# A change to a kernel

A Trainium2 kernel in raw Bass. Each change is traced through the code before it is run; then its result is given, and at the end why.

## The inputs

From the reference program:

~~~python
D_MODEL = 1024
BATCH = 1
SEQ = 1024
DEPTH = 2
D_PLE = 256
N_MIXERS = 2
GDN_HEADS = 8
GDN_DK = 128
GDN_DV = 128
GDN_CONV = 4
GDN_CHUNK = 64
GDN_QK = GDN_HEADS * GDN_DK
GDN_V = GDN_HEADS * GDN_DV
GDN_IN = 2 * GDN_QK + 2 * GDN_V + 2 * GDN_HEADS
FOX_HEADS = 16
FOX_DH = 64
FOX_BLOCK = 128
FOX_W = FOX_HEADS * FOX_DH
FOX_IN = 4 * FOX_W + FOX_HEADS
N_GDN = (DEPTH + 1) // 2
N_FOX = DEPTH // 2
DN_ALPHA = (2 * DEPTH) ** 0.25
DN_BETA = (8 * DEPTH) ** -0.25
LN_EPS = 1e-5
RMS_EPS = 1e-6
kernel_name = 'hybrid_gdn_fox_deepnorm_ple'
F32 = jnp.float32
_drawn_inputs = setup_inputs
def setup_inputs(seed: int = 0) -> dict:
    key = jax.random.key(seed)
    ks = jax.random.split(key, 20)
    nrm = jax.random.normal
    x = nrm(ks[0], (BATCH, SEQ, D_MODEL), F32)
    p = nrm(ks[1], (DEPTH, BATCH, SEQ, D_PLE), F32)
    ln_g = 1.0 + 0.02 * nrm(ks[2], (DEPTH, D_MODEL), F32)
    ln_b = 0.02 * nrm(ks[3], (DEPTH, D_MODEL), F32)
    ple_w_gate = nrm(ks[4], (DEPTH, D_MODEL, D_MODEL), F32) * D_MODEL ** -0.5
    ple_w_proj = nrm(ks[5], (DEPTH, D_PLE, D_MODEL), F32) * D_PLE ** -0.5
    gdn_w_in = nrm(ks[6], (N_GDN, D_MODEL, GDN_IN), F32) * D_MODEL ** -0.5
    gdn_conv_w = nrm(ks[7], (N_GDN, GDN_CONV, 2 * GDN_QK + GDN_V), F32) * GDN_CONV ** -0.5
    gdn_a_log = jnp.log(jax.random.uniform(ks[8], (N_GDN, GDN_HEADS), F32, 1.0, 16.0))
    dt = jnp.exp(jax.random.uniform(ks[9], (N_GDN, GDN_HEADS), F32, np.log(1e-3), np.log(1e-1)))
    gdn_dt_bias = dt + jnp.log(-jnp.expm1(-dt))
    gdn_norm_g = 1.0 + 0.02 * nrm(ks[10], (N_GDN, GDN_DV), F32)
    gdn_w_out = nrm(ks[11], (N_GDN, GDN_V, D_MODEL), F32) * (GDN_V ** -0.5) * DN_BETA
    fox_w_in = nrm(ks[12], (N_FOX, D_MODEL, FOX_IN), F32) * D_MODEL ** -0.5
    fox_b_f = jax.random.uniform(ks[13], (N_FOX, FOX_HEADS), F32, 1.0, 5.0)
    fox_q_norm_g = 1.0 + 0.02 * nrm(ks[14], (N_FOX, FOX_DH), F32)
    fox_k_norm_g = 1.0 + 0.02 * nrm(ks[15], (N_FOX, FOX_DH), F32)
    fox_w_out = nrm(ks[16], (N_FOX, FOX_W, D_MODEL), F32) * (FOX_W ** -0.5) * DN_BETA
    return {'x': x, 'p': p, 'ln_g': ln_g, 'ln_b': ln_b, 'ple_w_gate': ple_w_gate,
            'ple_w_proj': ple_w_proj, 'gdn_w_in': gdn_w_in, 'gdn_conv_w': gdn_conv_w,
            'gdn_a_log': gdn_a_log, 'gdn_dt_bias': gdn_dt_bias, 'gdn_norm_g': gdn_norm_g,
            'gdn_w_out': gdn_w_out, 'fox_w_in': fox_w_in, 'fox_b_f': fox_b_f,
            'fox_q_norm_g': fox_q_norm_g, 'fox_k_norm_g': fox_k_norm_g, 'fox_w_out': fox_w_out}
def setup_inputs(seed=0):
    import zlib
    import numpy as np
    out = dict(_drawn_inputs(seed))
    spreads = {}
    factors = {'gdn_norm_g': 8.0, 'fox_q_norm_g': 8.0, 'fox_k_norm_g': 8.0}
    for name, (base, spread) in spreads.items():
        noise = np.random.default_rng([zlib.crc32(name.encode()), seed]).standard_normal(out[name].shape)
        drawn = base * np.exp(spread * noise) if base else spread * noise
        out[name] = __import__('jax').numpy.asarray(drawn.astype(out[name].dtype))
    for name, factor in factors.items():
        out[name] = (out[name] * factor).astype(out[name].dtype)
    return out
~~~

## The kernel

This version passes the check below. Parts that the changes do not touch are left out, as marked.

~~~python
import numpy as np
from contextlib import ExitStack
import concourse.bass as bass
from concourse import mybir
F32 = mybir.dt.float32
F32R = mybir.dt.float32r
ALU = mybir.AluOpType
ACT = mybir.ActivationFunctionType
P = 128
D = 1024
T = 1024
KT = D // P
NT = T // P
HALF = 512
H = 8
DK = 128
# ... lines 17 to 27 left out
    def sb(self, name, shape, dtype=F32):
        return self.enter_context(self.nc.sbuf_tensor(f"{self.name}_{name}", shape, dtype))
    def ps(self, name, shape):
        return self.enter_context(self.nc.psum_tensor(f"{self.name}_{name}", shape, F32))
    def sem(self, name):
        self.semaphores.append(self.nc.alloc_semaphore(f"{self.name}_{name}"))
        return self.semaphores[-1]
# ... lines 35 to 37 left out
class Step:
    def __init__(self, engine, own):
        self.engine, self.own, self.value = engine, own, {}
    def __call__(self, instruction, signal=None):
        sem = self.own if signal is None else signal
# ... lines 43 to 45 left out
def constants_program(pool, step, c):
    def select(ap, compare, fill, base, pattern, multiplier):
        step(pool.affine_select(out=ap, in_=ap, compare_op=compare, fill=fill, base=base,
                                pattern=pattern, channel_multiplier=multiplier))
# ... lines 50 to 59 left out
    view = c["odd_below"][:].rearrange("p (n two) -> p n two", two=2)[:, :, 0]
    step(pool.affine_select(out=view, in_=view, compare_op=ALU.not_equal, fill=-1.0, base=-1,
                            pattern=[[-2, P // 2]], channel_multiplier=1))
    for level in range(LEVELS):
# ... lines 64 to 73 left out
def transpose_input(nc, x, c, xh, xl, w_gate, gates, g_rows_dram):
    with Phase(nc, "in") as ph:
        sb, ps, sem = ph.sb, ph.ps, ph.sem
# ... lines 77 to 83 left out
        g_rows = sb("g_rows", [NT * H, P])
# ... lines 85 to 90 left out
        rows = ps("rows", [P, HALF])
# ... lines 92 to 104 left out
        def _(sp):
            for t in range(NT):
# ... lines 107 to 109 left out
                if t == 1:
                    sp.dma_start(ab_raw[:], w_gate["ab"].rearrange("(k p) n -> p k n", p=P)).then_inc(small_loaded, 16)
                    sp.dma_start(dt_bias[:], w_gate["dt_bias"].partition_broadcast(P)).then_inc(small_loaded, 16)
                    sp.dma_start(a_log[:], w_gate["a_log"].partition_broadcast(P)).then_inc(small_loaded, 16)
            sp.wait_ge(rows_made, 1)
            sp.dma_start(g_rows_dram, g_rows[:]).then_inc(g_out, 16)
# ... lines 116 to 122 left out
        def _(pe):
            def multiply_gates(half):
                pe.wait_ge(gate_low, 1)
                pe.wait_ge(low_made, NT * (half + 1))
                out, ts = ab_rows[:, half * HALF:(half + 1) * HALF], slice(half * HALF, (half + 1) * HALF)
# ... lines 128 to 142 left out
                                          x_tile[:, t % 2, k * P:(k + 1) * P], c["ident"][:])
# ... lines 144 to 154 left out
            pe.matmul(totals[:, 0:NT * H], c["ones"][:], g, start=True, stop=True).then_inc(g_summed, 1)
            pe.wait_ge(g_copied, 1)
            pe.transpose(rows[0:NT * H, 0:P], gates["g"][:].rearrange("p c h -> p (c h)"),
                         c["ident"][:]).then_inc(g_turned, 1)
        @block.scalar
        def _(act):
            step = Step(act, act_step)
            for n in range(2 * NT):
                t, half = n // 2, n % 2
                act.wait_ge(x_turned, n + 1)
                src = turned[half][:].rearrange("p (j t) -> p j t", j=4)
# ... lines 166 to 169 left out
            for half in range(2):
                ts = slice(half * HALF, (half + 1) * HALF)
# ... lines 172 to 186 left out
        def _(dve):
            step = Step(dve, dve_step)
            for n in range(2 * NT):
                t, half = n // 2, n % 2
                dve.wait_ge(high_made, n + 1)
                src = turned[half][:].rearrange("p (j t) -> p j t", j=4)
                where = (slice(None), slice(4 * half, 4 * half + 4), slice(t * P, (t + 1) * P))
                step(dve.tensor_tensor(xl[where], src, xh[where].bitcast(F32), ALU.subtract), low_made)
                if n == 5:
                    dve.wait_ge(gate_high, 1)
                    step(dve.tensor_tensor(ab_lo[:], ab_raw[:], ab_hi[:].bitcast(F32), ALU.subtract), gate_low)
            bias = dt_bias[:].unsqueeze(1).to_broadcast([P, NT, H])
            dve.wait_ge(exp_beta, 1)
            step(dve.tensor_scalar(work[0][:], work[0][:], 1.0, None, ALU.add))
            step(dve.reciprocal(gates["beta"][:], work[0][:]))
            step(dve.tensor_tensor(work[3][:], ab[:, :, H:2 * H], bias, ALU.add))
            step(dve.scalar_tensor_tensor(work[1][:], work[3][:], -1.0, work[3][:], ALU.mult, ALU.min), decays_made)
            dve.wait_ge(exp_alpha, 1)
            log_one_plus(dve, step, work[2], work[1], work[4], work[0])
            step(dve.scalar_tensor_tensor(work[0][:], work[3][:], 0.0, work[1][:], ALU.max, ALU.add))
            step(dve.scalar_tensor_tensor(work[5][:], work[0][:], -1.0,
                                          a_log[:].unsqueeze(1).to_broadcast([P, NT, H]),
                                          ALU.mult, ALU.mult), g_made)
            dve.wait_ge(g_summed, 1)
            summed = cums[:, 0:NT * H].rearrange("p (c h) -> p c h", h=H)
            total = totals[:, 0:NT * H].rearrange("p (c h) -> p c h", h=H)
            step(dve.tensor_copy(gates["g"][:], summed), g_copied)
            step(dve.tensor_tensor(work[0][:], total, gates["g"][:], ALU.subtract), g_copied)
            dve.wait_ge(e_made, 1)
            step(dve.scalar_tensor_tensor(gates["neg_beta_eg"][:], gates["neg_beta_eg"][:], -1.0,
                                          gates["beta"][:], ALU.mult, ALU.mult))
def log_one_plus(dve, step, y, out, z2, series):
    step(dve.tensor_scalar(z2[:], y[:], 2.0, None, ALU.add))
    step(dve.reciprocal(out[:], z2[:]))
    step(dve.tensor_tensor(y[:], y[:], out[:], ALU.mult))
    step(dve.tensor_tensor(z2[:], y[:], y[:], ALU.mult))
    step(dve.tensor_scalar(series[:], z2[:], 2.0 / 17, None, ALU.mult))
    for odd in (15, 13, 11, 9, 7, 5, 3):
# ... lines 225 to 238 stand in the diff
        w_raw = sb("w_raw", [P, 2, KT, P])
        w_hi = sb("w_hi", [P, 2, KT, P], F32R)
# ... lines 241 to 247 stand in the diff
        att_t = sb("att_t", [P, T])
        y = sb("y", [P, 2, T // 4])
# ... lines 250 to 255 stand in the diff
        taps = sb("taps", [P, TAPS, 3 * H])
        gain = sb("gain", [P, 1])
        eps = sb("gdn_eps", [P, 1])
# ... lines 259 to 265 stand in the diff
        unit_made, unit_taken, conv_made = sem("unit_made"), sem("unit_taken"), sem("conv_made")
# ... lines 267 to 276 stand in the diff
        ks_made, rest_made, tr_made, vn_made = sem("ks_made"), sem("rest_made"), sem("tr_made"), sem("vn_made")
        ds_made, s_made, o_made, o_taken = sem("ds_made"), sem("s_made"), sem("o_made"), sem("o_taken")
        block = ph.enter_context(nc.Block())
        def columns(j):
            head, kind = j // 4, j % 4
            return slice(kind * H * DK + head * DK, kind * H * DK + (head + 1) * DK)
        def chunk(n):
            return slice(n * P, (n + 1) * P)
        @block.sync
        def _(sp):
# ... lines 287 to 291 left out
            load(0)
            with nc.allow_non_contiguous_dma(reason="the taps of a channel on its partition"):
                for tap in range(TAPS):
                    sp.dma_start(taps[:, tap], conv_w[tap].rearrange("(b p) -> p b", p=P)).then_inc(small, 16)
# ... lines 296 to 308 stand in the diff
                        load(j)
        @block.gpsimd
        def _(pool):
            step = Step(pool, pool_step)
            def low_part(j):
                pool.wait_ge(w_high, j + 1)
# ... lines 315 to 321 stand in the diff
                        low_part(4 * it + s // 16 + 1)
                    if 0 <= p < H and s == AT_QK:
                        pool.wait_ge(qk_made, p + 1)
                        pool.wait_ge(eg_made, p + 1)
                        q = qkvz[:, p % 2, 0]
                        step(pool.tensor_tensor(q, q, eg[:], ALU.mult), q_decayed)
        @block.tensor
        def _(pe):
            def project(it, s):
# ... lines 331 to 335 left out
                        pe.wait_ge(unit_taken, n - 1)
                out, ts = unit[n % 2][:], slice(half * HALF, (half + 1) * HALF)
                pe.matmul(out, w_hi[:, j % 2, k, :], xh[:, k, ts], start=(k == 0), stop=False)
                pe.matmul(out, w_hi[:, j % 2, k, :], xl[:, k, ts], start=False, stop=False)
# ... lines 340 to 349 stand in the diff
                    mm = pe.transpose(out[:, chunk(n)], src[:, chunk(n)], c["ident"][:])
# ... lines 351 to 372 stand in the diff
                if s == AT_QK:
                    for n in range(NT):
# ... lines 375 to 384 stand in the diff
                        if what == 0:
                            if level == 0:
                                pe.wait_ge(inv2_copied, 2 * p + g + 1)
                            else:
                                pe.wait_ge(x_made, 12 * p + 2 * level - 1 + g)
                            for n in range(4):
                                mm = pe.matmul(as_blocks(w2[:, g * HALF + 64 * n:g * HALF + 64 * n + 64], level),
                                               lower[:, chunk(4 * g + n)],
                                               right_halves(inv_t[:, chunk(4 * g + n)], level), start=True, stop=True)
                            mm.then_inc(y_product, 1)
# ... lines 395 to 401 stand in the diff
                                mm = pe.matmul(w1[:, g * HALF + 64 * n:g * HALF + 64 * n + 64],
                                               inv[:, chunk(4 * g + n)], y[:, g, 64 * n:64 * n + 64],
                                               start=True, stop=True)
# ... lines 405 to 410 stand in the diff
                    if what == 0:
                        pe.wait_ge(s_made, 9 * p + n + 1)
                        pe.wait_ge(q_decayed, p + 1)
                        pe.matmul(w2[:, 0:P], k[:, chunk(n)], state[:, n % 2], start=True, stop=True).then_inc(ks_made, 1)
                        pe.matmul(w0[:, chunk(n)], state[:, n % 2], q[:, chunk(n)], start=True, stop=False)
                    if what == 1:
                        pe.wait_ge(x_made, 12 * p + 12)
                        pe.wait_ge(rest_made, NT * p + n + 1)
                        pe.matmul(w2[:, HALF:HALF + P], inv_t[:, chunk(n)], rest[:], start=True, stop=True
                                  ).then_inc(tr_made, 1)
                    if what == 2:
                        pe.wait_ge(vn_made, NT * p + n + 1)
# ... lines 423 to 437 stand in the diff
            def high_part(j):
                act.wait_ge(w_loaded[j % 2], 16 * (j // 2 + 1))
                if j >= 2:
                    act.wait_ge(unit_made, 2 * j - 2)
                step(act.activation(w_hi[:, j % 2], w_raw[:, j % 2], ACT.Copy), w_high)
            def take_unit(it, u):
                n, block_n, half = 8 * it + u, 3 * it + u // 2, u % 2
                act.wait_ge(unit_made, n + 1)
                if u >= 6:
                    if it >= 2:
                        act.wait_ge(o_done, it - 1)
                    step(act.activation(qkvz[:, it % 2, 3, half * HALF:(half + 1) * HALF], unit[n % 2][:], ACT.Copy),
                         unit_taken)
                    return
                if block_n >= 2:
                    act.wait_ge(conv_made, 2 * block_n - 2)
                at = TAPS - 1 + half * HALF
# ... lines 455 to 488 stand in the diff
                            step(act.activation(k_rows[:, chunk(n)], w0[:, chunk(n)], ACT.Copy,
                                                scale=gates["k_decay"][:, n, p:p + 1]),
                                 kd_made if n == NT - 1 else None)
# ... lines 492 to 498 stand in the diff
                        for g in range(2):
# ... lines 500 to 521 stand in the diff
            step = Step(dve, dve_step)
            step(dve.memset(raw[:, :, 0:TAPS - 1], 0.0))
            step(dve.memset(eps[:], RMS_EPS))
            dve.wait_ge(small, 16 * (TAPS + 1))
            def convolve(it, u, part):
                kind, half = u // 2, u % 2
                if part == 0:
                    dve.wait_ge(unit_taken, 8 * it + u + 1)
                src = raw[:, (3 * it + kind) % 2]
                out = qkvz[:, it % 2, kind, half * HALF:(half + 1) * HALF]
                tap = TAPS - 1 - part
                shifted = src[:, half * HALF + tap:half * HALF + tap + HALF]
                weight = taps[:, tap, kind * H + it:kind * H + it + 1]
                if part == 0:
                    step(dve.tensor_scalar(out, shifted, weight, None, ALU.mult))
# ... lines 537 to 578 stand in the diff
                    step(dve.tensor_tensor(att_t[:, 0:HALF], w1[:, 0:HALF], att_t[:, 0:HALF], ALU.mult))
                    step(dve.tensor_tensor(att_t[:, HALF:T], w1[:, HALF:T], att_t[:, HALF:T], ALU.mult), att_made)
                level, what = (s - AT_LEVELS) // 3, (s - AT_LEVELS) % 3
                if 0 <= level < LEVELS:
                    for g in range(2):
                        four = slice(g * HALF, g * HALF + 256)
                        if what == 0:
                            dve.wait_ge(y_product, 12 * p + 2 * level + g + 1)
                            mask = c["level_mask"][:, level].unsqueeze(1).to_broadcast([P, 4, P // 2])
                            step(dve.tensor_tensor(y[:, g].rearrange("p (n t) -> p n t", n=4),
                                                   w2[:, four].rearrange("p (n t) -> p n t", n=4), mask, ALU.mult),
                                 y_made)
                        if what == 1:
                            dve.wait_ge(x_product, 12 * p + 2 * level + g + 1)
                            x = right_halves(inv_t[:, g * HALF:(g + 1) * HALF], level)
                            step(dve.tensor_tensor(x, x, as_blocks(w1[:, four], level), ALU.add), x_made)
                n, what = (s - AT_CHUNKS) // 3, (s - AT_CHUNKS) % 3
                if 0 <= n < NT and s >= AT_CHUNKS:
                    if what == 0:
                        dve.wait_ge(ks_made, NT * p + n + 1)
                        step(dve.scalar_tensor_tensor(rest[:], w2[:, 0:P], gates["neg_beta_eg"][:, n, p:p + 1],
                                                      v_rows[:, chunk(n)], ALU.mult, ALU.add), rest_made)
                    if what == 1:
                        dve.wait_ge(tr_made, NT * p + n + 1)
                        step(dve.tensor_copy(v_new[:], w2[:, HALF:HALF + P]), vn_made)
                    if what == 2:
                        dve.wait_ge(ds_made, NT * p + n + 1)
# ... lines 606 to 620 stand in the diff
                        convolve(it, u, part)
def mixer_out(nc, c, o, turned, residual, w_out, ln_g, ln_b, w_hi, w_lo, x1, name):
    with Phase(nc, name) as ph:
        sb, ps, sem = ph.sb, ph.ps, ph.sem
# ... lines 625 to 629 left out
        gain, shift = sb("gain", [P, D]), sb("shift", [P, D])
        stats, moments = sb("stats", [P, 2, 2, 6]), sb("moments", [P, 2, 2])
        rstd, eps = sb("rstd", [P, 2]), sb("eps", [P, 1])
# ... lines 633 to 644 left out
        def _(sp):
# ... lines 646 to 655 left out
            sp.dma_start(gain[:], ln_g.partition_broadcast(P)).then_inc(ln_loaded, 16)
            sp.dma_start(shift[:], ln_b.partition_broadcast(P)).then_inc(ln_loaded, 16)
# ... lines 658 to 698 left out
        def halves(t):
            for half in range(2):
                ks = slice(4 * half, 4 * half + 4)
                src = flip[half][:].rearrange("p (k t) -> p k t", k=4) if turned else o[:, ks, t * P:(t + 1) * P]
# ... lines 703 to 767 left out
def gated_embedding(nc, c, x1, p_emb, w_gate, w_proj, out_dram, xh, xl, stored, name):
    KP = p_emb.shape[1] // P
    with Phase(nc, name) as ph:
        sb, ps, sem = ph.sb, ph.ps, ph.sem
# ... lines 772 to 812 left out
        def _(sp):
            def load_w(k):
                if k >= RAW:
                    sp.wait_ge(w_low, k - RAW + 1)
                src = w_proj[k * P:(k + 1) * P, :] if k < KP else w_gate[(k - KP) * P:(k - KP + 1) * P, :]
                sp.dma_start(w_raw[:, k % RAW], src).then_inc(w_loaded[k % RAW], 16)
# ... lines 819 to 832 left out
        def _(pe):
# ... lines 834 to 862 left out
            def gates(t, k):
# ... lines 864 to 947 left out
        def _(dve):
# ... lines 949 to 960 left out
            def add(t, half):
# ... lines 962 to 995 left out
FH = 16
DH = 64
PAIRS = FH // 2
WIDTH = FH * DH
def fox_values(nc, c, xh, xl, w_in, b_f, c_rows, values, gate_z):
    with Phase(nc, "fv") as ph:
        sb, ps, sem = ph.sb, ph.ps, ph.sem
# ... lines 1003 to 1006 left out
        bias = sb("bias", [P, FH])
        work = [sb(f"work{n}", [P, NT, FH]) for n in range(5)]
        rows = sb("rows", [P, P])
# ... lines 1010 to 1022 left out
        def _(sp):
            sp.dma_start(f_raw[:], w_in[:, 4 * WIDTH:4 * WIDTH + FH].rearrange("(k p) n -> p k n", p=P)
                         ).then_inc(small, 16)
            sp.dma_start(bias[:], b_f.partition_broadcast(P)).then_inc(small, 16)
# ... lines 1027 to 1034 left out
            sp.dma_start(c_rows, rows[:]).then_inc(stored, 16)
            sp.wait_ge(stored, 16)
        @block.tensor
        def _(pe):
            def multiply(n, t, k):
                ts, b = slice(t * P, (t + 1) * P), n % 2
# ... lines 1041 to 1048 left out
            for k in range(KT):
                for half in range(2):
                    out, ts = bank[NT - 2 + half][0:FH], slice(half * HALF, (half + 1) * HALF)
# ... lines 1052 to 1153 left out
AT_SUMS = 1
# ... lines 1155 to 1157 left out
def fox_attention(nc, c, xh, xl, w_in, q_gain, k_gain, c_rows, values, gate_z):
    with Phase(nc, "fa") as ph:
        sb, ps, sem = ph.sb, ph.ps, ph.sem
# ... lines 1161 to 1163 left out
        root = sb("root", [P, 2, T])
# ... lines 1165 to 1171 left out
        eps = sb("eps", [P, 1])
# ... lines 1173 to 1181 left out
        squared, summed, normed = sem("squared"), sem("summed"), sem("normed")
# ... lines 1183 to 1201 left out
        def _(sp):
# ... lines 1203 to 1213 left out
            for it in range(PAIRS + 1):
                if it >= 1:
                    for head in range(2):
# ... lines 1217 to 1219 left out
                        rows = c_rows.rearrange("(t h) s -> h t s", h=FH)[2 * p + head]
# ... lines 1221 to 1237 left out
            step(pool.tensor_copy(ident_b[:], c["ident"][:]), ready)
# ... lines 1239 to 1243 left out
        def _(pe):
            def project(it, s):
# ... lines 1246 to 1251 left out
                out, ts = unit[n % 2][:], slice(half * HALF, (half + 1) * HALF)
# ... lines 1253 to 1257 left out
            def score(p, n):
                head, i = n // NT, n % NT
                m = ITEMS * p + n
                if n == 0:
                    pe.wait_ge(normed, p + 1)
                if m:
                    pe.wait_ge(biased, m)
                rows = slice(head * DH, (head + 1) * DH)
# ... lines 1266 to 1272 left out
            def turn(p, n):
                i, m = n % NT, ITEMS * p + n
                pe.wait_ge(exped, m + 1)
                if m:
                    pe.wait_ge(flip_d, m)
                if by_scalar(m):
                    pe.wait_ge(flip_a, by_scalar(m))
                for b in range(i + 1):
                    mm = pe.transpose(turned[:, b * P:(b + 1) * P], probs[:, m % 3, b * P:(b + 1) * P], c["ident"][:])
                mm.then_inc(flipped, 1)
# ... lines 1283 to 1295 left out
            for it in range(PAIRS + 1):
                p = it - 1
                for s in range(F_STEPS):
# ... lines 1299 to 1302 left out
                    if s == AT_SUMS:
                        for kind in range(2):
                            pe.wait_ge(squared, 2 * p + kind + 1)
# ... lines 1306 to 1309 left out
                            for half in range(2):
                                ts = slice(half * HALF, (half + 1) * HALF)
                                mm = pe.matmul(scores[:, ts], halves[:], root[:, kind, ts], start=True, stop=True)
                            mm.then_inc(summed, 1)
# ... lines 1314 to 1321 left out
        def _(act):
# ... lines 1323 to 1335 left out
            for it in range(PAIRS + 1):
                p = it - 1
                for s in range(F_STEPS):
# ... lines 1339 to 1344 left out
                    if s == AT_SUMS:
                        nc.scalar.preload_act_table_set("natural_log_exp_and_others")
                        for kind in range(2):
                            act.wait_ge(summed, 2 * p + kind + 1)
# ... lines 1349 to 1372 left out
        def _(dve):
# ... lines 1374 to 1376 left out
            for it in range(1, PAIRS + 1):
                p = it - 1
                for s in range(F_STEPS):
# ... lines 1380 to 1384 left out
                    for e in items_of(s):
# ... lines 1386 to 1407 left out
                        if 0 <= n < ITEMS:
                            head, i, m = n // NT, n % NT, ITEMS * p + n
                            sums, inverse = total[:, m % 4:m % 4 + 1], share[:, m % 4:m % 4 + 1]
# ... lines 1411 to 1417 left out
def build_program(nc, a, out):
    g_rows = nc.dram_tensor("g_rows_scratch", (NT * H, P), F32, kind="Internal").ap()
    c_rows = nc.dram_tensor("c_rows_scratch", (NT * FH, P), F32, kind="Internal").ap()
    x2 = nc.dram_tensor("x2_scratch", (T, D), F32, kind="Internal").ap()
    with ExitStack() as ctx:
        x2_stored = ctx.enter_context(nc.semaphore("x2_stored"))
        output_stored = ctx.enter_context(nc.semaphore("output_stored"))
        sb = lambda n, s, d=F32: ctx.enter_context(nc.sbuf_tensor(n, s, d))
        c = {n: sb(n, [P, P]) for n in ("ident", "tri", "ones")}
        part_hi, part_lo = sb("part_hi", [P, KT, T], F32R), sb("part_lo", [P, KT, T], F32R)
        x1 = sb("x1", [P, NT, D])
        with ExitStack() as gdn:
            sb1 = lambda n, s, d=F32: gdn.enter_context(nc.sbuf_tensor(n, s, d))
            o_t = sb1("o_t", [P, H, T])
            with ExitStack() as masks:
                sb2 = lambda n, s, d=F32: masks.enter_context(nc.sbuf_tensor(n, s, d))
# ... lines 1434 to 1474 left out
~~~

## The check

Each version is built for the chip and then run in the instruction-level simulator with its race detector on. The run must end, and the outputs must be finite and agree with the reference within bounds. A version can fail by a data race, a semaphore race, a deadlock, NaN or inf, wrong values, a read of memory that it has not written, or a refusal by the build. The simulator fills memory that was never written with NaN and refuses most reads of bytes that still belong to an earlier tile. The race detector takes semaphore waits and drains, with what follows from them, as order. Queue order serves between TensorE's matmuls and transposes, except in the row-tile case below; on another engine it does not order a compute instruction's write after an earlier compute instruction's read, whatever the distance. It also counts as data races, when nothing orders them, two engines on one PSUM bank and 32-partition quadrant, reads included; two matmuls from different row tiles of one tiling mode into one bank and quadrant; and two Pool instructions in which different Q7 cores both read or both write the same 16 partitions, the cores being counted from each operand's start partition. A wait on an engine's compute instruction covers its earlier compute instructions. Most reads of SBUF or PSUM bytes last written under another tensor's name are refused, padding included.

## Change 1, to the kernel above

~~~diff
--- before.py
+++ after.py
@@ -225,14 +225,23 @@
         step(dve.scalar_tensor_tensor(series[:], series[:], 2.0 / odd, z2[:], ALU.add, ALU.mult))
     step(dve.scalar_tensor_tensor(out[:], series[:], 2.0, y[:], ALU.add, ALU.mult))
 STEPS = 8 * KT
-AT_VALUES = 3
-AT_NORMS = 6
-AT_KEYS = 14
-AT_KK = 15
-AT_QK = 17
-AT_FIRST = 20
-AT_LEVELS = 22
-AT_CHUNKS = 40
+AT_KK = 1
+AT_QK = 2
+AT_FIRST = 5
+AT_KEYS = 6
+AT_VALUES = 7
+AT_LEVELS = 10
+AT_CHUNKS = 28
+AT_TAKE = 40
+AT_SILU = 42
+AT_Q_SUMS = 45
+AT_K_SQUARES = 48
+AT_K_SUMS = 50
+AT_SQUARES = 52
+AT_DECAYS = 54
+AT_SUMS = 55
+AT_EXP = 57
+AT_EG = 60
 def delta_net(nc, c, xh, xl, gates, w_in, conv_w, norm_g, g_rows_dram, qkvz_space, o_t):
     with Phase(nc, "gdn") as ph:
         sb, ps, sem = ph.sb, ph.ps, ph.sem
@@ -241,7 +250,7 @@
         w_lo = sb("w_lo", [P, 2, KT, P], F32R)
         raw = sb("raw", [P, 2, TAPS - 1 + T])
         qkvz = qkvz_space[:].rearrange("p (b n) t -> p b n t", b=2)
-        g_rows = sb("g_bc", [P, 2, T])
+        g_rows = sb("g_bc", [P, T])
         lower = sb("lower", [P, T])
         inv = sb("inv", [P, T])
         inv_t = sb("inv_t", [P, T])
@@ -250,6 +259,7 @@
         k_rows = sb("k_rows", [P, T])
         v_rows = sb("v_rows", [P, T])
         eg = sb("eg", [P, T])
+        squares = sb("squares", [P, T])
         rest = sb("rest", [P, P])
         v_new = sb("v_new", [P, P])
         state = sb("state", [P, 2, P])
@@ -259,7 +269,7 @@
         unit = [ps(f"unit{n}", [P, HALF]) for n in range(2)]
         w0, w1, w2 = ps("w0", [P, T]), ps("w1", [P, T]), ps("w2", [P, T])
         w_loaded = [sem(f"w_loaded{n}") for n in range(2)]
-        g_loaded = [sem(f"g_loaded{n}") for n in range(2)]
+        g_loaded = sem("g_loaded")
         small = sem("taps_loaded")
         pool_step, act_step, dve_step = sem("gdn_pool_step"), sem("gdn_act_step"), sem("gdn_dve_step")
         w_high, w_low = sem("w_high"), sem("w_low")
@@ -267,10 +277,10 @@
         z_ready, v_ready, squared = sem("z_ready"), sem("v_ready"), sem("squared")
         v_turned, bv_made = sem("v_turned"), sem("bv_made")
         o_squared, o_summed, o_rms, o_done = sem("o_squared"), sem("o_summed"), sem("o_rms"), sem("o_done")
-        q_summed, k_summed, norms, normed = sem("q_summed"), sem("k_summed"), sem("norms"), sem("normed")
+        summed, norms, normed = sem("summed"), sem("norms"), sem("normed")
         exponents, decays, eg_made = sem("exponents"), sem("decays"), sem("eg_made")
         k_turned, kd_made = sem("k_turned"), sem("kd_made")
-        kk_made, lower_made, qk_made, att_made = sem("kk_made"), sem("lower_made"), sem("qk_made"), sem("att_made")
+        kk_made, qk_made, att_made = sem("kk_made"), sem("qk_made"), sem("att_made")
         q_decayed, inv2_made, inv2_turned, inv2_copied = sem("q_decayed"), sem("inv2_made"), sem("inv2_turned"), sem("inv2_copied")
         y_product, y_made, x_product, x_made = sem("y_product"), sem("y_made"), sem("x_product"), sem("x_made")
         t_turned, t_copied = sem("t_turned"), sem("t_copied")
@@ -296,13 +306,12 @@
                 sp.dma_start(gain[:], norm_g.rearrange("(p n) -> p n", n=1)).then_inc(small, 16)
             load(1)
             for it in range(H + 1):
-                p = it - 1
-                if p >= 0:
-                    if p >= 2:
-                        sp.wait_ge(eg_made, p - 1)
-                    rows = g_rows_dram.rearrange("(c h) t -> h c t", h=H)[p]
-                    sp.dma_start(g_rows[:, p % 2].rearrange("p (c t) -> p c t", c=NT),
-                                 rows.partition_broadcast(P)).then_inc(g_loaded[p % 2], 16)
+                if it < H:
+                    if it:
+                        sp.wait_ge(eg_made, it)
+                    rows = g_rows_dram.rearrange("(c h) t -> h c t", h=H)[it]
+                    sp.dma_start(g_rows[:].rearrange("p (c t) -> p c t", c=NT),
+                                 rows.partition_broadcast(P)).then_inc(g_loaded, 16)
                 for b in range(4):
                     j = 4 * it + b + 2
                     if it < H and j < 4 * H:
@@ -315,7 +324,7 @@
                 step(pool.tensor_tensor(w_lo[:, j % 2], w_raw[:, j % 2], w_hi[:, j % 2].bitcast(F32),
                                         ALU.subtract), w_low)
             low_part(0)
-            for it in range(H + 2):
+            for it in range(H + 1):
                 p = it - 1
                 for s in range(STEPS):
                     if it < H and s % 16 == 4 and 4 * it + s // 16 + 1 < 4 * H:
@@ -340,10 +349,10 @@
                 mm = pe.matmul(out, w_lo[:, j % 2, k, :], xh[:, k, ts], start=False, stop=(k == KT - 1))
                 if k == KT - 1:
                     mm.then_inc(unit_made, 1)
-            def column_sums(out, src, signal):
-                for half in range(2):
+            def column_sums(outs, src, signal):
+                for half, out in enumerate(outs):
                     ts = slice(half * HALF, (half + 1) * HALF)
-                    mm = pe.matmul(out[:, ts], c["ones"][:], src[:, ts], start=True, stop=True)
+                    mm = pe.matmul(out, c["ones"][:], src[:, ts], start=True, stop=True)
                 mm.then_inc(signal, 1)
             def turn(out, src, signal, chunks):
                 for n in chunks:
@@ -351,22 +360,10 @@
                 mm.then_inc(signal, 1)
             def head_work(p, s):
                 q, k, v = (qkvz[:, p % 2, n] for n in range(3))
-                if s == AT_VALUES:
-                    pe.wait_ge(v_ready, p + 1)
+                if s == AT_KK:
+                    pe.wait_ge(normed, 2 * p + 2)
                     if p:
                         pe.wait_ge(s_made, 9 * p)
-                    turn(w1, v, v_turned, range(NT))
-                if s == AT_NORMS:
-                    pe.wait_ge(squared, 2 * p + 2)
-                    pe.wait_ge(bv_made, p + 1)
-                    column_sums(w1, lower, q_summed)
-                    column_sums(w2, inv, k_summed)
-                if s == AT_KEYS:
-                    pe.wait_ge(normed, p + 1)
-                    if p:
-                        pe.wait_ge(o_rms, p)
-                    turn(w0, k, k_turned, range(NT))
-                if s == AT_KK:
                     for n in range(NT):
                         mm = pe.matmul(w2[:, chunk(n)], k[:, chunk(n)], k[:, chunk(n)], start=True, stop=True)
                     mm.then_inc(kk_made, 1)
@@ -375,10 +372,20 @@
                         mm = pe.matmul(w1[:, chunk(n)], k[:, chunk(n)], q[:, chunk(n)], start=True, stop=True)
                     mm.then_inc(qk_made, 1)
                 if s == AT_FIRST:
-                    pe.wait_ge(kd_made, p + 1)
                     for g in range(2):
                         pe.wait_ge(inv2_made, 2 * p + g + 1)
-                        turn(w0, inv, inv2_turned, range(4 * g, 4 * g + 4))
+                        turn(w2, inv, inv2_turned, range(4 * g, 4 * g + 4))
+                if s == AT_KEYS:
+                    if p:
+                        pe.wait_ge(o_rms, p)
+                    turn(w0, k, k_turned, range(NT))
+                if s == AT_VALUES:
+                    pe.wait_ge(v_ready, p + 1)
+                    pe.wait_ge(att_made, p + 1)
+                    turn(w1, v, v_turned, range(NT))
+                if s == AT_SUMS:
+                    pe.wait_ge(o_squared, p + 1)
+                    column_sums((w0[:, 0:HALF], w0[:, HALF:T]), eg, o_summed)
                 level, what = (s - AT_LEVELS) // 3, (s - AT_LEVELS) % 3
                 if 0 <= level < LEVELS:
                     for g in range(2):
@@ -395,7 +402,7 @@
                         if what == 1:
                             pe.wait_ge(y_made, 12 * p + 2 * level + g + 1)
                             if level == 0:
-                                pe.wait_ge(att_made, p + 1)
+                                pe.wait_ge(bv_made, p + 1)
                             else:
                                 pe.wait_ge(t_copied, 10 * p + 2 * level - 1 + g)
                             for n in range(4):
@@ -405,6 +412,8 @@
                             mm.then_inc(x_product, 1)
                         if what == 2 and level < LEVELS - 1:
                             pe.wait_ge(x_made, 12 * p + 2 * level + g + 1)
+                            if level == 0:
+                                pe.wait_ge(kd_made, p + 1)
                             turn(w0, inv_t, t_turned, range(4 * g, 4 * g + 4))
                 n, what = (s - AT_CHUNKS) // 3, (s - AT_CHUNKS) % 3
                 if 0 <= n < NT and s >= AT_CHUNKS:
@@ -423,15 +432,20 @@
                         pe.matmul(w1[:, 0:P], k_rows[:, chunk(n)], v_new[:], start=True, stop=True).then_inc(ds_made, 1)
                         pe.matmul(w0[:, chunk(n)], v_new[:], att_t[:, chunk(n)], start=False, stop=True
                                   ).then_inc(o_made, 1)
-            for it in range(H + 2):
+            for it in range(H + 1):
                 for s in range(STEPS):
                     if it < H:
                         project(it, s)
-                    if it >= 2 and s == AT_NORMS:
-                        pe.wait_ge(o_squared, it - 1)
-                        column_sums(w0, eg, o_summed)
-                    if 1 <= it <= H:
+                    if it >= 1:
                         head_work(it - 1, s)
+                    if it < H and s in (AT_Q_SUMS, AT_K_SUMS):
+                        kind = int(s == AT_K_SUMS)
+                        pe.wait_ge(squared, 2 * it + kind + 1)
+                        if kind:
+                            pe.wait_ge(norms, 2 * it + 1)
+                        elif it:
+                            pe.wait_ge(o_taken, 2 * it - 1)
+                        column_sums((w1[:, HALF:T], w0[:, 0:HALF]), squares, summed)
         @block.scalar
         def _(act):
             step = Step(act, act_step)
@@ -455,34 +469,50 @@
                 step(act.activation(raw[:, block_n % 2, at:at + HALF], unit[n % 2][:], ACT.Copy), unit_taken)
             def root(out, sums, signal, scale):
                 nc.scalar.preload_act_table_set("natural_log_exp_and_others")
-                step(act.activation(out, sums[:], ACT.Ln, bias=eps[:, 0:1], scale=scale))
-                step(act.activation(out, out, ACT.Exp, scale=-0.5), signal)
+                for half, part in enumerate(sums):
+                    step(act.activation(out[:, half * HALF:(half + 1) * HALF], part, ACT.Ln, bias=eps[:, 0:1],
+                                        scale=scale))
+                step(act.activation(out[:], out[:], ACT.Exp, scale=-0.5), signal)
+            def own_work(h, s):
+                q, k = qkvz[:, h % 2, 0], qkvz[:, h % 2, 1]
+                if s == AT_SILU:
+                    act.wait_ge(conv_made, 6 * h + 4)
+                    step(act.activation(q, q, ACT.Silu))
+                    step(act.activation(k, k, ACT.Silu))
+                    if h:
+                        act.wait_ge(normed, 2 * h)
+                    step(act.activation(squares[:], q, ACT.Square), squared)
+                if s == AT_K_SQUARES:
+                    act.wait_ge(normed, 2 * h + 1)
+                    step(act.activation(squares[:], k, ACT.Square), squared)
+                if s in (AT_Q_SUMS, AT_K_SUMS):
+                    act.wait_ge(summed, 2 * h + int(s == AT_K_SUMS) + 1)
+                    root(squares, (w1[:, HALF:T], w0[:, 0:HALF]), norms, 1.0)
+                if s == AT_EXP:
+                    act.wait_ge(exponents, 2 * h + 1)
+                    step(act.activation(lower[:], lower[:], ACT.Exp, scale=-1.0), decays)
+                    act.wait_ge(exponents, 2 * h + 2)
+                    step(act.activation(att_t[:], att_t[:], ACT.Exp), decays)
+                if s == AT_EG:
+                    if h:
+                        act.wait_ge(o_done, h)
+                    step(act.activation(eg[:], g_rows[:], ACT.Exp), eg_made)
             high_part(0)
             act.wait_ge(small, 16 * (TAPS + 1))
-            for it in range(H + 2):
+            for it in range(H + 1):
                 p = it - 1
                 for s in range(STEPS):
                     if it < H and s % 16 == 4 and 4 * it + s // 16 + 1 < 4 * H:
                         high_part(4 * it + s // 16 + 1)
                     if it < H and s % 8 == 0 and s:
                         take_unit(it, s // 8 - 1)
-                    if it >= 2 and s == AT_NORMS:
-                        act.wait_ge(o_summed, it - 1)
-                        root(eg[:], w0, o_rms, 1.0 / DK)
-                    if not 1 <= it <= H:
+                    if it < H:
+                        own_work(it, s)
+                    if p < 0:
                         continue
-                    if s == AT_NORMS:
-                        act.wait_ge(q_summed, p + 1)
-                        root(inv_t[:], w1, norms, 1.0)
-                        act.wait_ge(k_summed, p + 1)
-                        root(att_t[:], w2, norms, 1.0)
-                        act.wait_ge(exponents, 2 * p + 1)
-                        step(act.activation(lower[:], lower[:], ACT.Exp, scale=-1.0), decays)
-                        act.wait_ge(exponents, 2 * p + 2)
-                        step(act.activation(att_t[:], att_t[:], ACT.Exp), decays)
-                        if p:
-                            act.wait_ge(o_done, p)
-                        step(act.activation(eg[:], g_rows[:, p % 2], ACT.Exp), eg_made)
+                    if s == AT_SUMS:
+                        act.wait_ge(o_summed, p + 1)
+                        root(eg, (w0[:, 0:HALF], w0[:, HALF:T]), o_rms, 1.0 / DK)
                     if s == AT_KEYS:
                         act.wait_ge(k_turned, p + 1)
                         for n in range(NT):
@@ -492,7 +522,7 @@
                     if s == AT_FIRST:
                         for g in range(2):
                             act.wait_ge(inv2_turned, 2 * p + g + 1)
-                            step(act.activation(inv_t[:, g * HALF:(g + 1) * HALF], w0[:, g * HALF:(g + 1) * HALF],
+                            step(act.activation(inv_t[:, g * HALF:(g + 1) * HALF], w2[:, g * HALF:(g + 1) * HALF],
                                                 ACT.Copy), inv2_copied)
                     level, what = (s - AT_LEVELS) // 3, (s - AT_LEVELS) % 3
                     if 0 <= level < LEVELS - 1 and what == 2:
@@ -500,22 +530,18 @@
                             act.wait_ge(t_turned, 10 * p + 2 * level + g + 1)
                             step(act.activation(inv[:, g * HALF:(g + 1) * HALF], w0[:, g * HALF:(g + 1) * HALF],
                                                 ACT.Copy), t_copied)
-                    if s == AT_CHUNKS + 3 * 4:
-                        act.wait_ge(o_made, NT * p + 4)
+                    if s == AT_TAKE:
+                        act.wait_ge(o_made, NT * p + NT // 2)
                         step(act.activation(o_t[:, p, 0:HALF], w0[:, 0:HALF], ACT.Copy), o_taken)
-                if 1 <= it <= H:
-                    act.wait_ge(o_made, NT * p + NT)
-                    step(act.activation(o_t[:, p, HALF:T], w0[:, HALF:T], ACT.Copy), o_taken)
-                    step(act.activation(eg[:], o_t[:, p], ACT.Square), o_squared)
+                    if s == AT_SQUARES:
+                        act.wait_ge(o_made, NT * p + NT)
+                        step(act.activation(o_t[:, p, HALF:T], w0[:, HALF:T], ACT.Copy), o_taken)
+                        step(act.activation(eg[:], o_t[:, p], ACT.Square), o_squared)
                 if it < H:
                     take_unit(it, 7)
-                    q, k, v, z = (qkvz[:, it % 2, n] for n in range(4))
+                    v, z = qkvz[:, it % 2, 2], qkvz[:, it % 2, 3]
                     act.wait_ge(conv_made, 6 * it + 6)
                     step(act.activation(v, v, ACT.Silu), v_ready)
-                    step(act.activation(q, q, ACT.Silu))
-                    step(act.activation(lower[:], q, ACT.Square), squared)
-                    step(act.activation(k, k, ACT.Silu))
-                    step(act.activation(inv[:], k, ACT.Square), squared)
                     step(act.activation(z, z, ACT.Silu), z_ready)
         @block.vector
         def _(dve):
@@ -537,42 +563,52 @@
                 else:
                     step(dve.scalar_tensor_tensor(out, shifted, weight, out, ALU.mult, ALU.add),
                          conv_made if part == TAPS - 1 else None)
+            def own_work(h, s):
+                q, k = qkvz[:, h % 2, 0], qkvz[:, h % 2, 1]
+                if s == AT_Q_SUMS:
+                    dve.wait_ge(norms, 2 * h + 1)
+                    step(dve.scalar_tensor_tensor(q, q, DK ** -0.5, squares[:], ALU.mult, ALU.mult), normed)
+                if s == AT_K_SUMS:
+                    dve.wait_ge(norms, 2 * h + 2)
+                    step(dve.tensor_tensor(k, k, squares[:], ALU.mult), normed)
+                if s == AT_DECAYS:
+                    dve.wait_ge(g_loaded, 16 * (h + 1))
+                    for n in range(NT):
+                        step(dve.scalar_tensor_tensor(lower[:, chunk(n)], g_rows[:, chunk(n)],
+                                                      gates["g"][:, n, h:h + 1], c["above_big"][:],
+                                                      ALU.subtract, ALU.max), exponents if n == NT - 1 else None)
+                    if h:
+                        dve.wait_ge(o_made, NT * h)
+                    for n in range(NT):
+                        step(dve.scalar_tensor_tensor(att_t[:, chunk(n)], g_rows[:, chunk(n)],
+                                                      gates["g"][:, n, h:h + 1], c["below_neg"][:],
+                                                      ALU.subtract, ALU.min), exponents if n == NT - 1 else None)
             def head_work(p, s):
-                q, k = qkvz[:, p % 2, 0], qkvz[:, p % 2, 1]
+                if s == AT_KK:
+                    dve.wait_ge(kk_made, p + 1)
+                    dve.wait_ge(decays, 2 * p + 1)
+                    for g in range(2):
+                        for n in range(4 * g, 4 * g + 4):
+                            step(dve.scalar_tensor_tensor(lower[:, chunk(n)], w2[:, chunk(n)],
+                                                          gates["beta"][:, n, p:p + 1], lower[:, chunk(n)],
+                                                          ALU.mult, ALU.mult))
+                        four = slice(g * HALF, (g + 1) * HALF)
+                        view = lambda ap: ap[:, four].rearrange("p (n t) -> p n t", n=4)
+                        step(dve.tensor_tensor(view(inv), view(lower), c["odd_below"][:].unsqueeze(1).to_broadcast(
+                            [P, 4, P]), ALU.mult))
+                        step(dve.tensor_tensor(view(inv), view(inv), c["ident"][:].unsqueeze(1).to_broadcast(
+                            [P, 4, P]), ALU.add), inv2_made)
                 if s == AT_VALUES:
                     dve.wait_ge(v_turned, p + 1)
                     for n in range(NT):
                         step(dve.tensor_scalar(v_rows[:, chunk(n)], w1[:, chunk(n)], gates["beta"][:, n, p:p + 1], None,
                                                ALU.mult), bv_made if n == NT - 1 else None)
                     step(dve.memset(state[:, 0], 0.0), s_made)
-                if s == AT_NORMS:
-                    dve.wait_ge(norms, 2 * p + 1)
-                    step(dve.scalar_tensor_tensor(q, q, DK ** -0.5, inv_t[:], ALU.mult, ALU.mult))
-                    dve.wait_ge(norms, 2 * p + 2)
-                    step(dve.tensor_tensor(k, k, att_t[:], ALU.mult), normed)
-                    dve.wait_ge(g_loaded[p % 2], 16 * (p // 2 + 1))
-                    for n in range(NT):
-                        step(dve.scalar_tensor_tensor(lower[:, chunk(n)], g_rows[:, p % 2, chunk(n)],
-                                                      gates["g"][:, n, p:p + 1], c["above_big"][:],
-                                                      ALU.subtract, ALU.max), exponents if n == NT - 1 else None)
-                    for n in range(NT):
-                        step(dve.scalar_tensor_tensor(att_t[:, chunk(n)], g_rows[:, p % 2, chunk(n)],
-                                                      gates["g"][:, n, p:p + 1], c["below_neg"][:],
-                                                      ALU.subtract, ALU.min), exponents if n == NT - 1 else None)
-                if s == AT_KK:
-                    dve.wait_ge(kk_made, p + 1)
-                    dve.wait_ge(decays, 2 * p + 1)
-                    for n in range(NT):
-                        step(dve.scalar_tensor_tensor(lower[:, chunk(n)], w2[:, chunk(n)], gates["beta"][:, n, p:p + 1],
-                                                      lower[:, chunk(n)], ALU.mult, ALU.mult),
-                             lower_made if n % 4 == 3 else None)
-                    for g in range(2):
-                        four = slice(g * HALF, (g + 1) * HALF)
-                        view = lambda ap: ap[:, four].rearrange("p (n t) -> p n t", n=4)
-                        step(dve.tensor_tensor(view(inv), view(lower), c["odd_below"][:].unsqueeze(1).to_broadcast(
-                            [P, 4, P]), ALU.mult))
-                        step(dve.tensor_tensor(view(inv), view(inv), c["ident"][:].unsqueeze(1).to_broadcast(
-                            [P, 4, P]), ALU.add), inv2_made)
+                if s == AT_SUMS:
+                    dve.wait_ge(o_rms, p + 1)
+                    dve.wait_ge(z_ready, p + 1)
+                    step(dve.scalar_tensor_tensor(o_t[:, p], o_t[:, p], gain[:, 0:1], eg[:], ALU.mult, ALU.mult))
+                    step(dve.tensor_tensor(o_t[:, p], o_t[:, p], qkvz[:, p % 2, 3], ALU.mult), o_done)
                 if s == AT_QK:
                     dve.wait_ge(qk_made, p + 1)
                     dve.wait_ge(decays, 2 * p + 2)
@@ -606,15 +642,11 @@
                         step(dve.scalar_tensor_tensor(state[:, (n + 1) % 2], state[:, n % 2],
                                                       gates["last"][:, n, p:p + 1], w1[:, 0:P], ALU.mult, ALU.add),
                              s_made)
-            for it in range(H + 2):
+            for it in range(H + 1):
                 for s in range(STEPS):
-                    if it >= 2 and s == AT_NORMS:
-                        q = it - 2
-                        dve.wait_ge(o_rms, q + 1)
-                        dve.wait_ge(z_ready, q + 1)
-                        step(dve.scalar_tensor_tensor(o_t[:, q], o_t[:, q], gain[:, 0:1], eg[:], ALU.mult, ALU.mult))
-                        step(dve.tensor_tensor(o_t[:, q], o_t[:, q], qkvz[:, q % 2, 3], ALU.mult), o_done)
-                    if 1 <= it <= H:
+                    if it < H:
+                        own_work(it, s)
+                    if it >= 1:
                         head_work(it - 1, s)
                     u, part = s // 8 - 1, (s % 8 - 1) // 2
                     if it < H and 0 <= u < 6 and s % 2 == 1:
~~~

### Trace

1. Inventory, in diff order.
   - Step table renumbered; AT_TAKE to AT_EG added.
   - `g_rows` drops from [P,2,T] to [P,T], and `squares` [P,T] is added.
   - `g_loaded` becomes one semaphore. `summed` replaces `q_summed`/`k_summed`. `lower_made` is gone.
   - SP loads `g_rows` for head `it`.
   - Pool, PE, ACT and DVE loops shrink to H+1.
   - `column_sums` takes two outputs.
   - PE order is now KK, QK, FIRST (into w2), KEYS, VALUES, levels 10-27, chunks 28-51, SUMS 55, and own sums at 45 and 50 in w1 bank 1 and w0 bank 0.
   - ACT gains `own_work`; TAKE and SQUARES move.
   - DVE gains `own_work`, and KK is interleaved per half.

2. Space. `g_rows` loses T fp32 per partition and `squares` adds T, so the net is 0. PSUM stays at unit 2 + w0, w1, w2 at 2 each = 8 banks. Semaphores fall by three.

3. Removed waits: does anything still use `lower_made`? PE reads `lower` at level 0 after `inv2_copied`, which follows `inv2_turned`, then `inv2_made`, signalled by DVE after the `lower` products of that half. A wait on an engine's compute instruction covers its earlier compute instructions.

4. w2 at the head's start. KK waits `normed` 2p+2 and `s_made` 9p. Each head gives 1 + 8 = 9 `s_made`, so all DVE reads of w2 in head p-1 are done. FIRST writes w2 bank 0 after `inv2_made` 2p+1: DVE then reads only chunks 4-7, bank 1. Half 1 waits 2p+2 while ACT reads bank 0. The level 0 product into `w2[:, g*HALF...]` waits `inv2_copied` 2p+g+1. No two engines meet in a bank.

5. w1. QK writes both banks. Bank 0 was read by the state update (`s_made` 9p), bank 1 by the norm Ln of head p (`norms` 2p+2, then `normed` 2p+2). VALUES waits `att_made` p+1, after DVE read QK from w1. Level 0 x product waits `bv_made` p+1, after v_rows were taken. Chunk `ds` touches only `w1[:, 0:P]`, bank 0.

6. Own sums in w1 bank 1: can they meet DVE's x read of `w1[:, 512:768]`? PE waited `x_made` 12p+12 at s=29, before s=45. At s=50 PE waits `norms` 2it+1, so ACT has finished the q sums.

7. Own sums in w0 bank 0: do they overwrite o chunks 0-3? At s=45 PE waits `o_taken` 2it-1 = 2p+1, the TAKE of head p; TAKE waits `o_made` 8p+4, issued at s=28+9+2=39. Chunks 4-7 accumulate in bank 1. A start=True clears bits in its own 2 KiB bank only, by the Trainium skill's PSUM page, so the open group n=7 (49-51) keeps its bits. For it=0 there is no earlier reader.

8. w0 elsewhere. SUMS at 55 waits `o_squared` p+1; on ACT that follows the K Ln (s=50) and both o copies. KEYS waits `o_rms` p, with `normed` from KK covering p=0. Level 0 turn waits `kd_made`. Level 5 waits `t_copied` 10p+9 and 10p+10, so chunk 0 finds w0 read out.

9. `squares`. q Square waits `normed` 2h; k Square waits `normed` 2h+1; root overwrites after `summed`, so PE has read. DVE reads after `norms`. Each half's Ln writes its own half and Exp covers all; the signal sits on Exp. ACT reads `eps` after `summed`, from `squared`, from `conv_made`, which follows DVE's memset.

10. Silu timing. ACT at 42 waits `conv_made` 6h+4. Convolution of u=3 ends at s=39, signal 6h+4. q (u=0,1) and k (u=2,3) are complete; v still waits 6it+6 at the end.

11. qkvz reuse. Convolution of head `it` begins at s=9 into slot it%2, last used by head it-2. DVE waited `o_made` NT*(it-1) at DECAYS of iteration it-1, covering PE's reads and, through `q_decayed`, Pool's. v was covered by `v_turned`. z writing waits `o_done` it-1, and heads 0..it-2 are that many.

12. `eg` and `g_rows`. EG for head h waits `o_done` h, the DVE read of head h-1. Pool reads it at QK in the next iteration after `eg_made` p+1. SQUARES overwrites it after `o_made` 8p+8, which needs `q_decayed` p+1. Root overwrites it after `o_summed`. SP reloads `g_rows` after `eg_made` it; ACT had waited `exponents` 2h+2 first, so DVE's reads are finished too. DVE's `g_loaded` 16(h+1) has only one DMA in flight.

13. `lower`, `att_t`, `inv`, `inv_t`. DECAYS at 54 writes `lower` after DVE saw every `y_product` through level 5; `att_t` waits `o_made` NT*h. `inv` is rewritten at the next KK, after `x_product` of level 5 and hence after all `t_copied`. `inv_t` is rewritten after a new `inv2_turned`, behind the last `tr` matmul in PE order. `k_rows` likewise follows `k_turned`.

14. State. The memset moves to s=7, after `v_turned`, behind PE's old reads of state; PE chunk 0 waits 9p+1. `v_rows` are rewritten on the DVE that reads them. Lines 43-45 of Step are left out; the new steps use it as the surrounding ones do, and nothing printed lets its body be checked.

15. Deadlock, middle trip it=3. ACT 40 needs PE 39; ACT 42 needs DVE 39; PE 45 needs ACT 40 and 42; ACT 45 needs PE 45; DVE 45 needs ACT 45; ACT 48 needs DVE 45; PE 50 needs ACT 48; DVE 50 needs ACT 50. ACT 52 needs PE 51, PE 55 needs ACT 52, DVE 55 needs ACT 55, ACT 57 needs DVE 54, ACT 60 needs DVE 55. All point to earlier work. The DVE convolution at s=49 needs ACT's `unit_taken` at s=48, issued before K_SQUARES.

16. Weight loads: does SP waiting for `eg_made` it starve iteration it-1? Loads issued by then reach j=4(it-1)+5=4it+1; that iteration needs at most j=4it, at s=52. For it=1 that is j=5 against 4. The DMA for j=4it+2 is needed only in iteration it. `load` itself is left out.

17. Ends. it=0: ACT skips head work and PE and DVE guard it. it=8: only head 7 runs; KK waits `normed` 16 and `s_made` 63, both reached; SUMS gives `o_done` 8. The old it=9 held only head 7's finish, now at s=55. SP's it=8 does nothing for `g_rows`.

18. Operand rules. The new ACT and DVE operands are SBUF fp32 or PSUM reads; one Ln reads one bank. `column_sums` outputs are 512 fp32, one bank each. Values match: q scaled by DK**-0.5 times rsqrt, k by rsqrt, with Silu first.

19. Weighing. No fault survives. The riskiest new access is q/k sums in `w0[:, 0:HALF]` amid head p's chunks, closed by `pe.wait_ge(o_taken, 2 * it - 1)` and the bank split. The forecast is a pass, with remaining doubt in the omitted lines.

Verdict before the run: it passes the check (chance of passing: 88 in 100).

### Result

The version deadlocked.

~~~text
DeadlockException: Deadlock detected!
simulate(): machine quiescent with 46 timeline(s) still parked — deadlock:
  core 0 I-5045: parked on SemWait { wait: SyncWait { sync_type: semaphore, id: 120, ant_name: Some("gdn_o_summed"), wait_mode: sem_ge_imm, wait_value: Some(1), wait_reg: None }, receive_overhead_ns: 8 }
  core 0 I-530: parked on SemWait { wait: SyncWait { sync_type: semaphore, id: 110, ant_name: Some("gdn_w_low"), wait_mode: sem_ge_imm, wait_value: Some(6), wait_reg: None }, receive_overhead_ns: 0 }
  core 0 I-609: parked on SemWait { wait: SyncWait { sync_type: semaphore, id: 132, ant_name: Some("gdn_qk_made"), wait_mode: sem_ge_imm, wait_value: Some(1), wait_reg: None }, receive_overhead_ns: 8 }
  core 0 I-6340: parked on SemWait { wait: SyncWait { sync_type: semaphore, id: 121, ant_name: Some("gdn_o_rms"), wait_mode: sem_ge_imm, wait_value: Some(1), wait_reg: None }, receive_overhead_ns: 11 }
  core 0 I-954: parked on SemWait { wait: SyncWait { sync_type: semaphore, id: 119, ant_name: Some("gdn_o_squared"), wait_mode: sem_ge_imm, wait_value: Some(1), wait_reg: None }, receive_overhead_ns: 29 }
[cut]
~~~

## Trying a fix

The printed part of the message, cut after five waits, shows `o_summed`, `o_rms` and `o_squared` all parked at 1, with `qk_made` at 1 as well. `o_squared` 1 is awaited by PE under `if s == AT_SUMS`, yet `qk_made` 1 comes from PE at s=2, so PE stands before s=2. The change writes `AT_SUMS = 55`, but the module later assigns `AT_SUMS = 1` for `fox_attention`, and `delta_net` reads the global when called, after that. So at it=1, s=1 PE waits for `o_squared`, ACT for `o_summed` and DVE for `o_rms`; ACT's `o_squared` belongs to s=52. Pool's `qk_made` and the `w_low` 6 wait, likely SP's `load`, only follow. The repair needs a name of its own: renaming in `delta_net` touches three printed uses, whereas `fox_attention` has left-out lines. No other printed new step name is reassigned.

~~~diff
--- before.py
+++ after.py
@@ -240,5 +240,5 @@
 AT_SQUARES = 52
 AT_DECAYS = 54
-AT_SUMS = 55
+AT_O_SUMS = 55
 AT_EXP = 57
 AT_EG = 60
@@ -384,5 +384,5 @@
                     pe.wait_ge(att_made, p + 1)
                     turn(w1, v, v_turned, range(NT))
-                if s == AT_SUMS:
+                if s == AT_O_SUMS:
                     pe.wait_ge(o_squared, p + 1)
                     column_sums((w0[:, 0:HALF], w0[:, HALF:T]), eg, o_summed)
@@ -511,5 +511,5 @@
                     if p < 0:
                         continue
-                    if s == AT_SUMS:
+                    if s == AT_O_SUMS:
                         act.wait_ge(o_summed, p + 1)
                         root(eg, (w0[:, 0:HALF], w0[:, HALF:T]), o_rms, 1.0 / DK)
@@ -605,5 +605,5 @@
                                                ALU.mult), bv_made if n == NT - 1 else None)
                     step(dve.memset(state[:, 0], 0.0), s_made)
-                if s == AT_SUMS:
+                if s == AT_O_SUMS:
                     dve.wait_ge(o_rms, p + 1)
                     dve.wait_ge(z_ready, p + 1)
~~~

With `AT_O_SUMS` at 55, the head's sums follow `o_squared` at s=52 on ACT, and `fox_attention` keeps its step 1. No count or space total moves. The run stopped at the start of it=1, so the chunk steps, the shared banks of w0 and w1 and the last trip are still untested; recounting their waits finds no cycle or race. A further name clash in left-out lines 1155 to 1157 remains possible, but a pass is likely. Chance of passing: 87 in 100.

The patched version passed the check.

The run confirms the cause: with the three tests under `AT_O_SUMS` the program ends and its values agree, though the patched version was not run on a chip. The patch cures the fault and gives up no part of the change, since the waits return to the planned step 55. Tying `w_low` 6 to SP's `load` was a guess at left-out lines, marked as likely. No other printed place needs mending.

## Why change 1 failed

The rule is one of Python, not of the chip: a module-level name used inside a function is looked up when the function runs. Before the change, no printed line of `delta_net` used `AT_SUMS`, so the later assignment could not reach any of those lines. The page "Debugging Trainium Hangs" of the Trainium skill lists unsatisfiable semaphore waits as a cause of hangs, so a chip would hang as well (not run).

The trace in hindsight. Step 15 went wrong at "PE 55 needs ACT 52, DVE 55 needs ACT 55" and at "ACT 60 needs DVE 55". It took 55 from the diff without asking whether the name was bound again. Step 1 listed the constants and never compared them with the rest of the file, where the second assignment and another `if s == AT_SUMS:` are printed. Searching for each new name would have shown it before the run.

Steps 1, 8 and 17 contain the same error with "SUMS 55", "SUMS at 55" and "now at s=55", and the "No fault survives" of step 19 rests on it. With the value 1, the "All point to earlier work" of step 15 is false. Some lines next to `AT_SUMS = 1` are left out, so reading alone could not exclude another clash; the patched version passed with the other new names unchanged, so none of them makes the check fail.

To carry over. When a change adds or renames module-level constants, search the whole file for another assignment of each name. Functions called after the module has loaded see the last one, so a schedule traced with the first value can hide a deadlock.
